# A change to a kernel

A Trainium2 kernel in raw Bass. Each change is traced through the code before it is run; then its result is given, and at the end why.

## The inputs

From the reference program:

~~~python
D_MODEL = 1024
BATCH = 1
SEQ = 1024
DEPTH = 1
DEC_BATCH = 8
DEC_SEQ = 16
PAST_LEN = 1024
CHUNK = 64
D_RNN = 1024
N_LRU_BLOCKS = 16
LRU_BLOCK = D_RNN // N_LRU_BLOCKS
CONV_W = 4
LRU_C = 8.0
SB_HEADS = 4
SB_HEAD_DIM = 128
SB_WIDTH = SB_HEADS * SB_HEAD_DIM
Q_BLOCK = 128
KEY_BLOCK = 128
ML_HEADS = 4
ML_QK_DIM = 64
ML_V_DIM = 128
ML_QK_WIDTH = ML_HEADS * ML_QK_DIM
ML_V_WIDTH = ML_HEADS * ML_V_DIM
N_BRANCH = 3
N_EXPERTS = 32
TOP_K = 4
D_FF = 512
SWIGLU_LIMIT = 7.0
SWIGLU_ALPHA = 1.702
MAX_GROUP_BLOCK = 1024
D_PLE = 256
DN_ALPHA = (2 * DEPTH) ** 0.25
DN_BETA = (8 * DEPTH) ** -0.25
LN_EPS = 1e-5
IN_WIDTHS = (D_RNN, D_RNN, SB_WIDTH, SB_WIDTH, SB_WIDTH, ML_QK_WIDTH, ML_QK_WIDTH,
             ML_V_WIDTH, ML_V_WIDTH, ML_HEADS, ML_HEADS, N_BRANCH * D_MODEL)
N_IN = sum(IN_WIDTHS)
F_GATE_OFF = sum(IN_WIDTHS[:10])
F32 = jnp.float32
kernel_name = 'hybrid_streaming_encoder_step'
~~~

The reference program's inputs, by name, type and shape:

~~~text
x_prompt: float32 [1, 1024, 1024]
x_sample: float32 [8, 16, 1024]
cache_sb_k: float32 [1, 8, 1024, 4, 128]
cache_sb_v: float32 [1, 8, 1024, 4, 128]
state_conv: float32 [1, 8, 3, 1024]
state_lru: float32 [1, 8, 1024]
state_mlstm_c: float32 [1, 8, 4, 64, 128]
state_mlstm_n: float32 [1, 8, 4, 64]
state_mlstm_m: float32 [1, 8, 4]
p_prompt: float32 [1, 1, 1024, 256]
p_sample: float32 [1, 8, 16, 256]
w_in: float32 [1, 1024, 8200]
b_in: float32 [1, 8200]
conv_w: float32 [1, 4, 1024]
conv_b: float32 [1, 1024]
lru_wr: float32 [1, 16, 64, 64]
lru_br: float32 [1, 1024]
lru_wi: float32 [1, 16, 64, 64]
lru_bi: float32 [1, 1024]
lru_lambda: float32 [1, 1024]
ml_norm_g: float32 [1, 512]
w_pa: float32 [1, 1024, 1024]
w_pb: float32 [1, 512, 1024]
w_pc: float32 [1, 512, 1024]
w_out: float32 [1, 1024, 1024]
ln1_g: float32 [1, 1024]
ln1_b: float32 [1, 1024]
router_w: float32 [1, 1024, 32]
router_b: float32 [1, 32]
exp_w1: float32 [1, 32, 1024, 1024]
exp_b1: float32 [1, 32, 1024]
exp_w2: float32 [1, 32, 512, 1024]
exp_b2: float32 [1, 32, 1024]
ple_w: float32 [1, 256, 1024]
ple_gate_w: float32 [1, 1024, 1024]
ple_gate_b: float32 [1, 1024]
ln2_g: float32 [1, 1024]
ln2_b: float32 [1, 1024]
~~~

## The kernel

This version passes the check below. Parts that the changes do not touch are left out, as marked.

~~~python
from contextlib import ExitStack, contextmanager
import numpy as np
import concourse.bass as bass
from concourse import mybir
F32 = mybir.dt.float32
I32 = mybir.dt.int32
U32 = mybir.dt.uint32
F32R = mybir.dt.float32r
ALU = mybir.AluOpType
ACT = mybir.ActivationFunctionType
AX_X = mybir.AxisListType.X
P = 128
D = 1024
DT = D // P
# ... lines 15 to 17 left out
T = TP + TS
# ... lines 19 to 28 left out
NE, TOPK, FF = 32, 4, 512
# ... lines 30 to 39 left out
SLOTS = 192
NSLOT = T * TOPK + NE * SLOTS
MAXBLK = NSLOT // SLOTS
# ... lines 43 to 47 left out
    def sem(name):
        owned.append(nc.alloc_semaphore(name))
        return owned[-1]
# ... lines 51 to 53 left out
def banks(nc, ctx):
    return [ctx.enter_context(nc.psum_tensor(f"bank{i}", [P, 512], F32)) for i in range(8)]
def stage_constants(nc, g):
    with ExitStack() as ctx:
        sem = ctx.enter_context(stage_semaphores(nc))
        rows = ctx.enter_context(nc.sbuf_tensor("vector_rows", [P, P], F32))
        state_rows = ctx.enter_context(nc.sbuf_tensor("state_rows", [32, D], F32))
# ... lines 61 to 72 left out
        loads = [
            (rows[V_BIN:V_BIN + 40, :], g.b_in[0, 0:5120].rearrange("(r p) -> r p", p=P)),
            (rows[V_BMG:V_BMG + 24, :], g.b_in[0, O_MG:O_MG + 3072].rearrange("(r p) -> r p", p=P)),
            (rows[V_CW:V_CW + 32, :], g.conv_w[0].rearrange("j (r p) -> (j r) p", p=P)),
            (rows[V_CB:V_CB + 8, :], g.conv_b[0].rearrange("(r p) -> r p", p=P)),
            (rows[V_BR:V_BR + 8, :], g.lru_br[0].rearrange("(r p) -> r p", p=P)),
            (rows[V_BI:V_BI + 8, :], g.lru_bi[0].rearrange("(r p) -> r p", p=P)),
            (rows[V_LAM:V_LAM + 8, :], g.lru_lambda[0].rearrange("(r p) -> r p", p=P)),
# ... lines 81 to 88 left out
        def _(pool):
            fills = ((g.ident, 0.0), (g.tri_neg, -1.0), (g.ones, 1.0), (g.neg_ones, -1.0),
# ... lines 91 to 96 left out
            pool.affine_select(out=g.ident[:], in_=g.ident[:], compare_op=ALU.not_equal, fill=1.0,
# ... lines 98 to 118 left out
        def _(pe):
            pe.wait_ge(ident_ready, 1)
            pe.wait_ge(rows_in, 16 * len(loads))
            nc.tensor.transpose(g.bank[0][:, 0:P], rows[:], g.ident[:]).then_inc(turned, 1)
            for m in range(DT):
                last = nc.tensor.transpose(g.bank[1][:, m * 32:(m + 1) * 32],
                                           state_rows[:, m * P:(m + 1) * P], g.ident[0:32, 0:32])
# ... lines 126 to 152 left out
def stage_transpose_x(nc, g, xT):
    with ExitStack() as ctx:
        sem = ctx.enter_context(stage_semaphores(nc))
        x = ctx.enter_context(nc.sbuf_tensor("x_tokens", [P, NT, D], F32))
# ... lines 157 to 168 left out
        def _(pe):
            for n, (i, q) in enumerate(units):
# ... lines 171 to 173 left out
                for k in range(4):
                    last = nc.tensor.transpose(g.bank[n % 8][:, k * P:(k + 1) * P],
                                               x[:, i, (4 * q + k) * P:(4 * q + k + 1) * P], g.ident[:])
                last.then_inc(turned, 1)
        def move(eng, copy, parity):
            for n, (i, q) in enumerate(units):
# ... lines 180 to 189 left out
def stage_lru(nc, g, xT):
    with ExitStack() as ctx:
        sem = ctx.enter_context(stage_semaphores(nc))
        def sb(name, shape):
            return ctx.enter_context(nc.sbuf_tensor(name, shape, F32))
# ... lines 195 to 209 left out
        outrow = sb("state_out_rows", [36, D])
# ... lines 211 to 258 left out
        def _(pool):
# ... lines 260 to 264 left out
            for r, w in enumerate((g.lru_wr, g.lru_wi)):
# ... lines 266 to 270 left out
        def _(pe):
            def project(w, bank0):
                for k in range(DT):
                    for c, (lo, hi) in enumerate(CHUNKS):
# ... lines 275 to 277 left out
            def gates(m):
                pe.wait_ge(ua_ready, m + 1)
                for c, (lo, hi) in enumerate(CHUNKS):
# ... lines 281 to 303 left out
            for half in range(2):
                for k in range(4):
                    last = nc.tensor.transpose(g.bank[6 + half][0:36, k * P:(k + 1) * P],
                                               pack[:, 4 * half + k, :], g.ident[:])
                last.then_inc(pack_turned, 1)
        @block.scalar
        def _(act):
            def lru_gates(m):
                for c, (lo, hi) in enumerate(CHUNKS):
# ... lines 313 to 325 left out
            for m in range(DT):
# ... lines 327 to 338 left out
                for c, (lo, hi) in enumerate(CHUNKS):
# ... lines 340 to 409 left out
def stage_sb_project(nc, g, xT, qT, kT, v_tok):
    with ExitStack() as ctx:
        sem = ctx.enter_context(stage_semaphores(nc))
        def sb(name, shape):
            return ctx.enter_context(nc.sbuf_tensor(name, shape, F32))
# ... lines 415 to 431 left out
        def _(sp):
            for s, off in enumerate((O_SK, O_SV, O_SQ)):
# ... lines 434 to 438 left out
                if s == 0:
                    sp.dma_start(bias[:].rearrange("p a n -> p (a n)"),
                                 g.b_in[0:1, O_SK:O_SK + 1024].broadcast_to([P, 1024])).then_inc(bias_in, 16)
# ... lines 442 to 452 left out
        def _(pe):
            def turn_k(i):
# ... lines 455 to 457 left out
                for h in range(H):
                    last = nc.tensor.transpose(g.bank[6 + i % 2][:, h * P:(h + 1) * P],
                                               k_tok[:, i % 2, h * P:(h + 1) * P], g.ident[:])
# ... lines 461 to 518 left out
def stage_sb_prompt(nc, g, qT, kT, v_tok):
# ... lines 520 to 527 left out
    with ExitStack() as ctx:
        sem = ctx.enter_context(stage_semaphores(nc))
        def sb(name, shape):
            return ctx.enter_context(nc.sbuf_tensor(name, shape, F32))
# ... lines 532 to 552 left out
        def zb(n, lo=0):
# ... lines 554 to 668 left out
def stage_sb_sample(nc, g, qT, kT, v_tok):
# ... lines 670 to 672 left out
    with ExitStack() as ctx:
        sem = ctx.enter_context(stage_semaphores(nc))
        def sb(name, shape):
            return ctx.enter_context(nc.sbuf_tensor(name, shape, F32))
# ... lines 677 to 719 left out
        def _(pe):
            def turn(n, b):
# ... lines 722 to 726 left out
                for h in range(H):
                    last = nc.tensor.transpose(g.bank[4 + t % 4][:, h * P:(h + 1) * P],
                                               kc[:, f % KR, r, h * P:(h + 1) * P], g.ident[:])
# ... lines 730 to 795 left out
        def _(dve):
            mask = g.strict_s[:].unsqueeze(1).broadcast_to([P, H, P])
# ... lines 798 to 863 left out
def stage_ml_project(nc, g, xT, m):
    with ExitStack() as ctx:
        sem = ctx.enter_context(stage_semaphores(nc))
        def sb(name, shape):
            return ctx.enter_context(nc.sbuf_tensor(name, shape, F32))
# ... lines 869 to 913 left out
        def _(sp):
# ... lines 915 to 922 left out
            sp.dma_start(m.norm_g[:], g.ml_norm_g.broadcast_to([P, 512])).then_inc(norm_in, 16)
            for s, off in enumerate((O_MV, O_MO, O_MQ)):
# ... lines 925 to 931 left out
                if s == 0:
                    sp.dma_start(bias[:].rearrange("p a n -> p (a n)"),
                                 g.b_in[0:1, O_MV:O_MV + 1024].broadcast_to([P, 1024])).then_inc(bias_in, 16)
# ... lines 935 to 954 left out
        def _(pe):
# ... lines 956 to 964 left out
            def turn_gates():
                pe.wait_ge(rows_exp, 1)
                for q, row in enumerate((m.ig, lf2, m.fg, ig2)):
                    for i in range(NT):
                        col = (q * NT + i) * H
                        last = nc.tensor.transpose(g.bank[6][:, col:col + H], row[:, i * P:(i + 1) * P],
                                                   g.ident[0:H, 0:H])
# ... lines 972 to 1010 left out
            for i in range(NT):
# ... lines 1012 to 1014 left out
                for pair in range(2):
                    last = nc.tensor.transpose(g.bank[6 + i // 2 % 2][:, off + pair * P:off + (pair + 1) * P],
                                               m.kT[:, pair, i * P:(i + 1) * P], g.ident[:])
# ... lines 1018 to 1020 left out
        def _(dve):
# ... lines 1022 to 1045 left out
            for n, (o, a, c) in enumerate(zip(parts(lf2), parts(m.w), (m_prev[:, 0:8], m_prev[:, 8:16]))):
                nc.vector.tensor_tensor(o, a, c.unsqueeze(2).broadcast_to(list(a.shape)), ALU.add)
            for o, a, c in zip(parts(ig2), parts(m.ig), (w_end[:, 0:8], w_end[:, 8:16])):
                link(nc.vector.tensor_tensor(o, a, c.unsqueeze(2).broadcast_to(list(a.shape)), ALU.add))
# ... lines 1050 to 1063 left out
            nc.vector.tensor_copy(m.cols[:].rearrange("p q i h -> p (q i h)"), g.bank[6][:, 0:4 * NT * H]
# ... lines 1065 to 1074 left out
        def _(act):
            n = 0
            for lo, hi in CHUNKS:
                act.wait_ge(prod, n + 1)
                for a, row in enumerate((m.ig, m.fg)):
# ... lines 1080 to 1114 left out
def stage_mlstm(nc, g, m, ycT):
    U, S_IN, E_M, G_W = range(4)
    A = HD + 1
    with ExitStack() as ctx:
        sem = ctx.enter_context(stage_semaphores(nc))
        def sb(name, shape):
            return ctx.enter_context(nc.sbuf_tensor(name, shape, F32))
# ... lines 1122 to 1185 left out
        def _(pool):
# ... lines 1187 to 1198 left out
            for i in range(NT):
                if i >= 2:
                    pool.wait_ge(c_prod, i - 1)
                pool.tensor_tensor(kg[:, i % 2].rearrange("p (h d) -> p h d", h=H),
                                   m.k_tok[:, i, :].rearrange("p (h d) -> p h d", h=H),
                                   m.cols[:, G_W, i, :].unsqueeze(2).broadcast_to([P, H, QD]),
# ... lines 1205 to 1211 left out
        def _(pe):
            def scores(i):
                cols = slice(i * P, (i + 1) * P)
# ... lines 1215 to 1217 left out
                for h in range(H):
                    out = g.bank[0][:, h * P:(h + 1) * P]
                    nc.tensor.matmul(out, g.sel[:, h, :], m.w[:, cols], start=True, stop=False)
                    last = nc.tensor.matmul(out, g.ident[:], mask[:], start=False, stop=True)
# ... lines 1222 to 1224 left out
                for h in range(H):
                    last = nc.tensor.matmul(g.bank[1][:, h * P:(h + 1) * P], m.kT[:, h // 2, cols],
                                            m.qz[:, h, cols], start=True, stop=True)
                last.then_inc(s_bank, 1)
            scores(0)
            for i in range(NT):
                cols = slice(i * P, (i + 1) * P)
# ... lines 1232 to 1240 left out
                for h in range(H):
                    out = g.bank[2 + h // 2][:, (h % 2) * A:(h % 2 + 1) * A]
                    if i < NT - 1:
                        last = nc.tensor.matmul(out, m.qz[:, h, cols], c_state[:, h // 2, :], start=True, stop=True)
# ... lines 1245 to 1281 left out
            for i in range(NT):
# ... lines 1283 to 1285 left out
                for h in range(H):
                    last = nc.tensor.transpose(g.bank[2 + i % 2][:, h * P:(h + 1) * P],
                                               hc[:, i, h * P:(h + 1) * P], g.ident[:])
                last.then_inc(yc_turned, 1)
        @block.scalar
        def _(act):
            for i in range(NT):
# ... lines 1293 to 1295 left out
                for h in range(H):
                    last = nc.scalar.activation(dexp[:, h, :], g.bank[0][:, h * P:(h + 1) * P], ACT.Exp,
                                                bias=m.cols[:, U, i, h:h + 1])
# ... lines 1299 to 1302 left out
                for h in range(H):
                    last = nc.scalar.activation(inter[:, h, :], g.bank[2 + h // 2][:, (h % 2) * A:(h % 2 + 1) * A],
                                                ACT.Copy, scale=m.cols[:, S_IN, i, h:h + 1])
# ... lines 1306 to 1313 left out
        def _(dve):
# ... lines 1315 to 1326 left out
            for i in range(NT):
# ... lines 1328 to 1348 left out
                link(nc.vector.tensor_tensor(den[:, 0], den[:, 1], m.cols[:, E_M, i, :], ALU.max))
                link(nc.vector.reciprocal(den[:, 2], den[:, 0]))
                link(nc.vector.tensor_tensor(hc[:, i, :].rearrange("p (h e) -> p h e", h=H), num[:, :, 0:HD],
                                             den[:, 2].unsqueeze(2).broadcast_to([P, H, HD]), ALU.mult))
# ... lines 1353 to 1372 left out
def stage_mix(nc, g, xT, yT):
# ... lines 1374 to 1377 left out
    with ExitStack() as ctx:
        sem = ctx.enter_context(stage_semaphores(nc))
        def sb(name, shape, dt=F32):
            return ctx.enter_context(nc.sbuf_tensor(name, shape, dt))
# ... lines 1382 to 1406 left out
        def _(sp):
            w_in_t = g.w_in[0].rearrange("(k p) n -> p k n", p=P)
            for j, (r, m) in enumerate(PAIRS):
                if j >= WR:
                    sp.wait_ge(w_split, j - WR + 1)
                sp.dma_start(wg[:, j % WR], w_in_t[:, :, O_MG + r * D + m * P:O_MG + r * D + (m + 1) * P]
# ... lines 1413 to 1418 left out
                for half, done in enumerate((yb_done, yc_done)):
# ... lines 1420 to 1424 left out
        def _(pe):
            for n, (r, m, c) in enumerate(units):
# ... lines 1427 to 1456 left out
        def _(act):
# ... lines 1458 to 1466 left out
            for n, (r, m, c) in enumerate(units):
# ... lines 1468 to 1477 left out
        def _(dve):
# ... lines 1479 to 1488 left out
            for n, (r, m, c) in enumerate(units):
# ... lines 1490 to 1498 left out
        def _(pool):
            for n, (r, m, c) in enumerate(units):
# ... lines 1501 to 1505 left out
def stage_out(nc, g, mixT, x1T):
    R = 3
    with ExitStack() as ctx:
        sem = ctx.enter_context(stage_semaphores(nc))
        def sb(name, shape):
            return ctx.enter_context(nc.sbuf_tensor(name, shape, F32))
        w = sb("w_out_sb", [P, DT, D])
        x = sb("x_residual", [P, R, D])
        norm = sb("ln1_scale_shift", [P, 2, D])
        zero = sb("zero_row", [1, D])
# ... lines 1516 to 1537 left out
        def _(sp):
# ... lines 1539 to 1542 left out
            sp.dma_start(w[:, :, 512:D], wv[:, :, 512:D]).then_inc(w_second, 16)
            for i in range(NT):
# ... lines 1545 to 1549 left out
                if i == 0:
                    for a, v in enumerate((g.ln1_g, g.ln1_b)):
                        sp.dma_start(norm[:, a, :], v.broadcast_to([P, D])).then_inc(norm_in, 16)
        @block.tensor
        def _(pe):
            def turn(i):
                pe.wait_ge(x1_ready, i + 1)
                for half in range(2):
# ... lines 1558 to 1560 left out
                    for k in range(4):
                        last = nc.tensor.transpose(g.bank[4 + n % 4][:, k * P:(k + 1) * P],
                                                   x[:, i % R, (4 * half + k) * P:(4 * half + k + 1) * P], g.ident[:])
# ... lines 1564 to 1636 left out
def stage_route(nc, g, x1T):
    R = 3
    with ExitStack() as ctx:
        sem = ctx.enter_context(stage_semaphores(nc))
        def sb(name, shape, dt=F32):
            return ctx.enter_context(nc.sbuf_tensor(name, shape, dt))
# ... lines 1643 to 1647 left out
        top_f = sb("top8_index_f", [P, NT, TOPK])
        eid = sb("expert_ids", [P, NE])
        one_hot = sb("one_hot", [P, NT, TOPK, NE])
        picked = sb("picked", [P, NT, NE])
        rank = sb("rank", [P, NT, NE])
        before = sb("picked_before_tile", [P, NT + 1, NE])
        blocks = sb("blocks", [P, 4, NE])
        gsum = sb("gate_sum", [P, NT, 1])
        dest_f = sb("dest_f", [P, NT * TOPK])
        bid = sb("block_ids", [P, MAXBLK])
        cmp = sb("block_compare", [P, MAXBLK, NE])
        ctl_f = sb("control_f", [P, 1 + MAXBLK])
        code = sb("pick_codes", [P, NT, TOPK], I32)
        dest = sb("pick_slots", [P, NT * TOPK], I32)
        fill = sb("unused_slots", [P, NSLOT // 64], I32)
        wg = sb("ple_gate_w_sb", [P, DT, D])
        wp = sb("ple_w_sb", [P, 2, D])
        bg = sb("ple_gate_bias", [P, D])
        p_tok = sb("p_tokens", [P, NT, PLE])
        pT = sb("pT", [P, 2, T])
        x1 = sb("x1_rows", [P, R, D])
# ... lines 1669 to 1694 left out
        def _(sp):
            sp.dma_start(rw[:], g.router_w[0].rearrange("(k p) e -> p k e", p=P)).then_inc(rw_in, 16)
            sp.dma_start(rb[:], g.router_b.broadcast_to([P, NE])).then_inc(rw_in, 16)
# ... lines 1698 to 1702 left out
            sp.dma_start(bg[:], g.ple_gate_b.broadcast_to([P, D])).then_inc(w_in, 16)
            sp.wait_ge(ids_ready, 1)
            sp.dma_start(g.table_d.rearrange("(p c) o -> p (c o)", p=64), fill[0:64, :]).then_inc(fill_out, 16)
# ... lines 1706 to 1710 left out
        def _(pool):
            pool.memset(fill[:], T * TOPK).then_inc(ids_ready, 1)
            pool.iota(code[:], pattern=[[P * TOPK, NT], [1, TOPK]], base=0, channel_multiplier=TOPK)
            pool.iota(eid[:], pattern=[[1, NE]], base=0, channel_multiplier=0, allow_small_or_imprecise_dtypes=True)
            pool.iota(bid[:], pattern=[[1, MAXBLK]], base=0, channel_multiplier=0,
# ... lines 1716 to 1719 left out
            for i in range(NT):
                for k in range(TOPK):
                    c = i * TOPK + k
                    pool.indirect_dma_start(
                        out=g.table_d, out_offset=bass.IndirectOffsetOnAxis(ap=dest[:, c:c + 1], axis=0),
                        in_=code[:, i, k:k + 1], in_offset=None).then_inc(scattered, 16)
            pool.wait_ge(scattered, 16 * NT * TOPK)
        @block.tensor
        def _(pe):
# ... lines 1729 to 1735 left out
            for i in range(NT):
                if i >= 4:
                    pe.wait_ge(p_moved, i // 2 - 1)
                for k in range(2):
                    last = nc.tensor.transpose(g.bank[6 + i // 2 % 2][:, (k * 2 + i % 2) * P:(k * 2 + i % 2 + 1) * P],
                                               p_tok[:, i, k * P:(k + 1) * P], g.ident[:])
# ... lines 1742 to 1745 left out
            for n, (i, half) in enumerate(units):
# ... lines 1747 to 1755 left out
                cols = slice(half * 512, (half + 1) * 512)
                for k in range(DT):
                    nc.tensor.matmul(gate[:], x1T[:, k, i * P:(i + 1) * P], wg[:, k, cols], start=(k == 0),
                                     stop=(k == DT - 1))
                for k in range(2):
                    last = nc.tensor.matmul(proj[:], pT[:, k, i * P:(i + 1) * P], wp[:, k, cols], start=(k == 0),
# ... lines 1762 to 1764 left out
        def _(act):
# ... lines 1766 to 1773 left out
            for n, (i, half) in enumerate(units):
# ... lines 1775 to 1782 left out
        def _(dve):
# ... lines 1784 to 1805 left out
            def pick():
                dve.wait_ge(logit_prod, 1)
                link(nc.vector.tensor_tensor(lg[:], g.bank[0][:, 0:NT * NE].rearrange("p (i e) -> p i e", i=NT),
                                             rb[:].unsqueeze(1).broadcast_to([P, NT, NE]), ALU.add))
# ... lines 1810 to 1815 left out
                link(nc.vector.tensor_copy(top_f[:], top_i[:, :, 0:TOPK]))
                nc.vector.tensor_tensor(g.gates[:].rearrange("p (i k) -> p i k", k=TOPK), top[:, :, 0:TOPK],
                                        top[:, :, 0:1].broadcast_to([P, NT, TOPK]),
# ... lines 1819 to 1821 left out
                link(nc.vector.tensor_tensor(flat, eid[:].unsqueeze(1).broadcast_to([P, NT * TOPK, NE]),
                                             top_f[:].rearrange("p i k -> p (i k)").unsqueeze(2).broadcast_to(
                                                 [P, NT * TOPK, NE]), ALU.is_equal))
# ... lines 1825 to 1828 left out
                gv = g.gates[:].rearrange("p (i k) -> p i k", k=TOPK)
                link(nc.vector.tensor_reduce(gsum[:], gv, AX_X, ALU.add))
                link(nc.vector.reciprocal(gsum[:], gsum[:]))
                nc.vector.tensor_tensor(gv, gv, gsum[:].broadcast_to([P, NT, TOPK]), ALU.mult)
            def place():
# ... lines 1834 to 1844 left out
                for j in range(1, T // SLOTS):
                    link(nc.vector.scalar_tensor_tensor(out=nblk, in0=count_e, scalar=float(j * SLOTS), in1=nblk,
# ... lines 1847 to 1849 left out
                link(nc.vector.tensor_scalar(base, base, float(SLOTS), None, ALU.mult))
                link(nc.vector.tensor_tensor(rank[:], rank[:], base.unsqueeze(1).broadcast_to([P, NT, NE]), ALU.add))
                for k in range(TOPK):
# ... lines 1853 to 1856 left out
                link(nc.vector.tensor_tensor(cmp[:], upto.unsqueeze(1).broadcast_to([P, MAXBLK, NE]),
                                             bid[:].unsqueeze(2).broadcast_to([P, MAXBLK, NE]), ALU.is_le))
# ... lines 1859 to 1866 left out
                if n < len(units):
                    add_bias(n)
                if n == 7:
                    place()
                if n:
                    add_residual(n - 1)
def stage_experts(nc, g):
    S0, S1 = P, SLOTS - P
    ROWS = ((0, S0), (S0, S1))
    HF = FF // 2
    OUTS = ((6, 1, 0), (7, 1, 1), (4, 0, 0), (5, 0, 1))
    with ExitStack() as ctx:
        sem = ctx.enter_context(stage_semaphores(nc))
        def sb(name, shape, dt=F32):
            return ctx.enter_context(nc.sbuf_tensor(name, shape, dt))
        w1 = sb("expert_w1", [P, 2, DT, 2, HF])
        w2 = sb("expert_w2", [P, FT, D])
        w1_lo = sb("expert_w1_low", [P, 2, DT, 2, HF], F32R)
# ... lines 1885 to 1895 stand in the diff
        gt = sb("gate_part", [P, 2, SLOTS])
        up = sb("up_part", [P, 2, SLOTS])
        low = sb("low_part_and_bias", [P, 2, 2, SLOTS])
        act_t = sb("expert_act", [P, 2, SLOTS])
        act_hi = sb("expert_act_high", [P, FT, SLOTS], F32R)
# ... lines 1901 to 1913 stand in the diff
        t_high = sem("e_t_high")
        t_moved = sem("e_t_moved")
        w1_high = sem("e_w1_high")
        w1_split = sem("e_w1_split")
        w1_last_split = sem("e_w1_last_split")
        w1_all_split = sem("e_w1_all_split")
        w2_high = sem("e_w2_high")
        w2_split = sem("e_w2_split")
        h_ready = sem("e_h_ready")
        h_free = sem("e_h_free")
        low_ready = sem("e_low_ready")
        gate_sum = sem("e_gate_sum")
        clipped = sem("e_clipped")
        up_step = sem("e_up_step")
        sig_ready = sem("e_sig_ready")
        glu_step = sem("e_glu_step")
        act_ready = sem("e_act_ready")
        act_high = sem("e_act_high")
        act_split = sem("e_act_split")
        y_ready = sem("e_y_ready")
        y_free = sem("e_y_free")
# ... lines 1935 to 1937 left out
        def full_turns(eng):
            return eng.value_load(g.ctl[0:1, 0:1], min_val=T * TOPK // SLOTS // 2 - 1, max_val=MAXBLK // 2 - 1)
        def each_block(eng, step):
            last = full_turns(eng)
            with eng.Fori(0, last, 1) as it:
                for par in range(2):
                    step(2 * it + par, par, 2)
            for par in range(2):
                step(2 * last + par, par, 1 - par)
        def expert_of(eng, n):
            return eng.value_load(g.ctl[0:1, bass.ds(n + 1, 1)], min_val=0, max_val=NE - 1)
        def w1_chunk(tile, f):
            return tile[:, f // 2, :, :, f % 2 * P:(f % 2 + 1) * P]
        @block.sync
        def _(sp):
            def load_w1(e, pair):
                src = g.exp_w1[0][bass.ds(e, 1)].rearrange("o (k p) n -> p (o k) n", p=P)
                for part in range(2):
                    lo = part * FF + pair * HF
                    sp.dma_start(w1[:, pair, :, part, :], src[:, :, lo:lo + HF]).then_inc(w1_in[pair], 16)
# ... lines 1958 to 1965 stand in the diff
            e = expert_of(sp, 0)
            load_w1(e, 0)
# ... lines 1968 to 1974 stand in the diff
            sp.wait_ge(w1_all_split, 1)
            load_w1(e, 1)
            def step(n, par, ahead):
                if ahead:
# ... lines 1979 to 1992 stand in the diff
            def wait(semaphore, value):
# ... lines 1994 to 2003 stand in the diff
                wait(idx_ready, 2 * n + 2)
                for r, (lo, rows) in enumerate(ROWS):
                    pool.indirect_dma_start(
# ... lines 2007 to 2016 stand in the diff
                                   w1_chunk(w1_hi, FT - 1).bitcast(F32), ALU.subtract).then_inc(w1_last_split, 1)
# ... lines 2018 to 2040 stand in the diff
                pool.nop().then_inc(y_left, 1)
            each_block(pool, step)
        @block.tensor
        def _(pe):
            def turn_rows(m, q):
                pe.wait_ge(xg_in, 32 * m + 32)
                pe.wait_ge(t_moved, 4 * m + q + 1)
                for k in range(2):
# ... lines 2049 to 2056 stand in the diff
            pe.wait_ge(b1_in, 32)
# ... lines 2058 to 2064 stand in the diff
                n4 = 4 * n
                for f in range(FT):
                    if f < FT - 1:
                        pe.wait_ge(w1_split, 3 * n + f + 1)
                    else:
                        pe.wait_ge(w1_last_split, n + 1)
                    pe.wait_ge(h_free, n4 + f + 1)
                    if f == 1:
                        pe.wait_ge(y_free, n4 + 4)
                    for part in range(2):
                        out = g.bank[2 + f % 2 * 2 + part]
                        for k in range(DT):
                            if f == 0 and part == 0 and k % 2 == 0:
                                pe.wait_ge(t_moved, n4 + k // 2 + 3)
                            hi, lo = (w1_chunk(tile, f)[:, k, part, :] for tile in (w1_hi, w1_lo))
                            nc.tensor.matmul(out[:, 0:2 * SLOTS], hi, xgT[:, par, k].rearrange("p a s -> p (a s)"),
                                             start=(k == 0), stop=(k == DT - 1), skip_group_check=True)
                            last = nc.tensor.matmul(out[:, 0:SLOTS], lo, xgT[:, par, k, 0, :], start=False,
                                                    stop=(k == DT - 1), skip_group_check=True)
                    last.then_inc(h_ready, 1)
                    if ahead:
                        turn_rows(n + 1, f)
                for f in range(FT):
                    pe.wait_ge(w2_split, n4 + f + 1)
                    pe.wait_ge(act_split, n4 + f + 1)
                    for bank, r, half in OUTS:
                        lo, rows = ROWS[r]
                        if f == 0 and bank == 4:
                            pe.wait_ge(h_free, n4 + 6)
                        out, cols = g.bank[bank][0:rows, :], slice(half * 512, (half + 1) * 512)
                        a_hi, a_lo = act_hi[:, f, lo:lo + rows], act_lo[:, f, lo:lo + rows]
                        nc.tensor.matmul(out, a_hi, w2_hi[:, f, cols], start=(f == 0), stop=False)
                        nc.tensor.matmul(out, a_hi, w2_lo[:, f, cols], start=False, stop=False)
                        last = nc.tensor.matmul(out, a_lo, w2_hi[:, f, cols], start=False, stop=(f == FT - 1))
                        if f == FT - 1:
                            last.then_inc(y_ready, 1)
            each_block(pe, step)
        @block.scalar
        def _(act):
            def w1_high_part(f, m):
                act.wait_ge(w1_in[f // 2], 32 * m + 32)
                nc.scalar.copy(w1_chunk(w1_hi, f), w1_chunk(w1, f)).then_inc(w1_high, 1)
# ... lines 2107 to 2113 stand in the diff
                    for q in range(4):
                        rows_high_part(0, 0, q)
            def step(n, par, ahead):
                n4 = 4 * n
                for f in range(FT):
                    act.wait_ge(h_ready, n4 + f + 1)
                    act.wait_ge(b1_picked, n + 1)
                    for part in range(2):
                        last = nc.scalar.activation(low[:, f % 2, part, :],
                                                    g.bank[2 + 2 * (f % 2) + part][:, SLOTS:2 * SLOTS],
                                                    ACT.Identity, bias=b1[:, par, part * FT + f:part * FT + f + 1])
                    last.then_inc(low_ready, 1)
                    act.wait_ge(clipped, n4 + f + 1)
                    nc.scalar.activation(low[:, f % 2, 0, :], gt[:, f % 2, :], ACT.Sigmoid,
                                         scale=1.702).then_inc(sig_ready, 1)
                    act.wait_ge(w2_in, 32 * n + 32)
                    nc.scalar.copy(w2_hi[:, f, :], w2[:, f, :]).then_inc(w2_high, 1)
                    act.wait_ge(act_ready, n4 + f + 1)
                    nc.scalar.copy(act_hi[:, f, :], act_t[:, f % 2, :]).then_inc(act_high, 1)
                    if ahead:
                        rows_high_part(1 - par, n + 1, f)
                if ahead:
                    for f in range(FT):
                        w1_high_part(f, n + 1)
            each_block(act, step)
        @block.vector
        def _(dve):
            def w1_low_part(f, m4):
                dve.wait_ge(w1_high, m4 + f + 1)
                nc.vector.tensor_tensor(w1_chunk(w1_lo, f), w1_chunk(w1, f), w1_chunk(w1_hi, f).bitcast(F32),
                                        ALU.subtract).then_inc(w1_split, 1)
# ... lines 2145 to 2152 stand in the diff
            for f in range(FT - 1):
                w1_low_part(f, 0)
                if f == 0:
                    for q in range(4):
                        rows_low_part(0, 0, q)
            def step(n, par, ahead):
                n4 = 4 * n
                e = expert_of(dve, n)
                nc.vector.tensor_copy(b1[:, par, :], b1T[:, bass.ds(e, 1), :].rearrange("p o f -> p (o f)")
                                      ).then_inc(b1_picked, 1)
                dve.wait_ge(b1_picked, n + 1)
                for f in range(FT):
                    s = f % 2
                    dve.wait_ge(h_ready, n4 + f + 1)
                    gate, lift = g.bank[2 + 2 * s], g.bank[3 + 2 * s]
                    dve.wait_ge(low_ready, n4 + f + 1)
                    nc.vector.tensor_tensor(gt[:, s, :], gate[:, 0:SLOTS], low[:, s, 0, :], ALU.add
                                            ).then_inc(gate_sum, 1)
                    nc.vector.tensor_tensor(up[:, s, :], lift[:, 0:SLOTS], low[:, s, 1, :], ALU.add
# ... lines 2172 to 2179 left out
                    nc.vector.scalar_tensor_tensor(out=up[:, s, :], in0=up[:, s, :], scalar=1.0, in1=gt[:, s, :],
                                                   op0=ALU.add, op1=ALU.mult).then_inc(glu_step, 1)
                    dve.wait_ge(glu_step, n4 + f + 1)
                    dve.wait_ge(sig_ready, n4 + f + 1)
                    nc.vector.tensor_tensor(act_t[:, s, :], up[:, s, :], low[:, s, 0, :],
                                            ALU.mult).then_inc(act_ready, 1)
                    dve.wait_ge(w2_high, n4 + f + 1)
                    nc.vector.tensor_tensor(w2_lo[:, f, :], w2[:, f, :],
                                            w2_hi[:, f, :].bitcast(F32), ALU.subtract).then_inc(w2_split, 1)
                    dve.wait_ge(act_high, n4 + f + 1)
                    nc.vector.tensor_tensor(act_lo[:, f, :], act_t[:, s, :], act_hi[:, f, :].bitcast(F32),
                                            ALU.subtract).then_inc(act_split, 1)
                    if ahead:
                        rows_low_part(1 - par, n + 1, f)
                if ahead:
                    for f in range(FT - 2):
                        w1_low_part(f, n4 + 4)
                dve.wait_ge(y_left, n + 1)
# ... lines 2198 to 2206 stand in the diff
def stage_combine(nc, g):
    with ExitStack() as ctx:
        sem = ctx.enter_context(stage_semaphores(nc))
        def sb(name, shape):
            return ctx.enter_context(nc.sbuf_tensor(name, shape, F32))
        res = sb("residual", [P, NT, D])
        rows = sb("expert_rows", [P, NT, TOPK, D])
        norm = sb("ln2_scale_shift", [P, 2, D])
        stats = sb("ln2_stats", [P, NT, 2, 6])
        mv = sb("ln2_mean_var", [P, NT, 2])
        shift = sb("ln2_shift", [P, NT, 1])
        norm_in = sem("k_norm_in")
        res_in = [sem(f"k_res_in{i}") for i in range(NT)]
        rows_in = [sem(f"k_rows_in{i}") for i in range(NT)]
        first_ready = sem("k_first_ready")
        first_added = sem("k_first_added")
        added = sem("k_added")
        stat_ready = sem("k_stat_ready")
# ... lines 2225 to 2231 left out
        y_out = sem("k_y_out")
        block = ctx.enter_context(nc.Block())
        @block.sync
        def _(sp):
            for i in range(NT):
                sp.dma_start(res[:, i, :], g.residual_d[i]).then_inc(res_in[i], 16)
                sp.dma_start(rows[:, i], g.y_d[i * P * TOPK:(i + 1) * P * TOPK, :].rearrange(
                    "(p k) d -> p k d", k=TOPK)).then_inc(rows_in[i], 16)
                if i == 0:
                    for a, v in enumerate((g.ln2_g, g.ln2_b)):
                        sp.dma_start(norm[:, a, :], v.broadcast_to([P, D])).then_inc(norm_in, 16)
            yp = g.o_y_p[0].rearrange("(i p) d -> i p d", p=P)
            for i in range(NT):
                sp.wait_ge(y_ready, i + 1)
                dst = yp[i] if i < NT - 1 else g.o_y_s.rearrange("b t d -> (b t) d")
                sp.dma_start(dst, res[:, i, :]).then_inc(y_out, 16)
            sp.wait_ge(y_out, 16 * NT)
        @block.vector
        def _(dve):
            def add_rows(i):
                dve.wait_ge(first_added, i + 1)
                for k in range(1, TOPK):
                    c = i * TOPK + k
                    nc.vector.scalar_tensor_tensor(out=res[:, i, :], in0=rows[:, i, k, :], scalar=g.gates[:, c:c + 1],
                                                   in1=res[:, i, :], op0=ALU.mult, op1=ALU.add).then_inc(added, 1)
                    dve.wait_ge(added, (TOPK - 1) * i + k)
# ... lines 2258 to 2278 left out
        def _(pool):
            def add_first(i):
                pool.wait_ge(first_ready, i + 1)
                pool.wait_ge(res_in[i], 16)
                pool.tensor_tensor(res[:, i, :], res[:, i, :], rows[:, i, 0, :], ALU.add
# ... lines 2284 to 2292 left out
        def _(act):
            def gate_first(i):
                act.wait_ge(rows_in[i], 16)
                nc.scalar.activation(rows[:, i, 0, :], rows[:, i, 0, :], ACT.Copy,
                                     scale=g.gates[:, i * TOPK:i * TOPK + 1]).then_inc(first_ready, 1)
# ... lines 2298 to 2306 left out
def build_program(nc, i, o):
    g = Shared()
    (g.x_prompt, g.x_sample, g.cache_k, g.cache_v, g.state_conv, g.state_lru, g.state_c, g.state_n,
     g.state_m, g.p_prompt, g.p_sample, g.w_in, g.b_in, g.conv_w, g.conv_b, g.lru_wr, g.lru_br,
     g.lru_wi, g.lru_bi, g.lru_lambda, g.ml_norm_g, g.w_pa, g.w_pb, g.w_pc, g.w_out, g.ln1_g, g.ln1_b,
     g.router_w, g.router_b, g.exp_w1, g.exp_b1, g.exp_w2, g.exp_b2, g.ple_w, g.ple_gate_w,
# ... lines 2313 to 2316 left out
    g.x1_d = nc.dram_tensor("x1_scratch", (T + 1, D), F32).ap()
    g.residual_d = nc.dram_tensor("residual_scratch", (NT, P, D), F32).ap()
    g.table_d = nc.dram_tensor("slot_table_scratch", (NSLOT, 1), I32).ap()
    g.y_d = nc.dram_tensor("expert_rows_scratch", (T * TOPK, D), F32).ap()
    with ExitStack() as ctx:
        def sb(name, shape, dt=F32):
            return ctx.enter_context(nc.sbuf_tensor(name, shape, dt))
        g.bank = banks(nc, ctx)
        g.ident, g.eps = sb("ident", [P, P]), sb("ln_eps", [P, 1])
        g.gates = sb("expert_gates", [P, NT * TOPK])
        g.ctl = sb("loop_control", [P, 1 + MAXBLK], I32)
        with ExitStack() as trunk:
            def tb(name, shape):
                return trunk.enter_context(nc.sbuf_tensor(name, shape, F32))
# ... lines 2331 to 2342 left out
            with ExitStack() as early:
# ... lines 2344 to 2354 left out
                with ExitStack() as recur:
                    def rb(name, shape):
                        return recur.enter_context(nc.sbuf_tensor(name, shape, F32))
# ... lines 2358 to 2360 left out
                    m.w, m.cols = rb("ml_w_row", [H, T]), rb("ml_cols", [P, 4, NT, H])
                    m.s_old, m.norm_g = rb("ml_s_old", [P, H, 16]), rb("ml_norm", [P, 512])
                    with ExitStack() as rows:
                        m.ig = rows.enter_context(nc.sbuf_tensor("ml_ig_row", [H, T], F32))
                        m.fg = rows.enter_context(nc.sbuf_tensor("ml_fg_row", [H, T], F32))
# ... lines 2366 to 2373 left out
def kernel(**inputs):
    import concourse.bacc as bacc
    from concourse.bass_utils import run_bass_kernel_spmd
    names = ("x_prompt", "x_sample", "cache_sb_k", "cache_sb_v", "state_conv", "state_lru", "state_mlstm_c",
             "state_mlstm_n", "state_mlstm_m", "p_prompt", "p_sample", "w_in", "b_in", "conv_w", "conv_b",
             "lru_wr", "lru_br", "lru_wi", "lru_bi", "lru_lambda", "ml_norm_g", "w_pa", "w_pb", "w_pc", "w_out",
             "ln1_g", "ln1_b", "router_w", "router_b", "exp_w1", "exp_b1", "exp_w2", "exp_b2", "ple_w",
             "ple_gate_w", "ple_gate_b", "ln2_g", "ln2_b")
    shapes = ((1, TP, D), (NB, LS, D), (1, 1, TP, H, HD), (1, 1, TP, H, HD), (1, 1, CW - 1, D), (1, 1, D),
              (1, 1, H, QD, HD), (1, 1, H, QD), (1, 1, H), (1, NB, LS, H, HD), (1, NB, LS, H, HD),
              (1, NB, CW - 1, D), (1, NB, D), (1, NB, H, QD, HD), (1, NB, H, QD), (1, NB, H))
# ... lines 2385 to 2388 left out
    outs = [nc.dram_tensor(f"out_{n}", shape, F32, kind="ExternalOutput").ap() for n, shape in enumerate(shapes)]
# ... lines 2390 to 2392 left out
~~~

## The check

Each version is built for the chip and then run in the instruction-level simulator with its race detector on. The run must end, and the outputs must be finite and agree with the reference within bounds. A version can fail by a data race, a semaphore race, a deadlock, NaN or inf, wrong values, a read of memory that it has not written, or a refusal by the build. The simulator fills memory that was never written with NaN and refuses most reads of bytes that still belong to an earlier tile.

## Change 1, to the kernel above

~~~diff
--- before.py
+++ after.py
@@ -1885,11 +1885,12 @@
         w2_lo = sb("expert_w2_low", [P, FT, D], F32R)
         w1_hi = sb("expert_w1_high", [P, 2, DT, 2, HF], F32R)
         w2_hi = sb("expert_w2_high", [P, FT, D], F32R)
-        b2 = sb("expert_b2", [P, 2, D])
+        b2 = sb("expert_b2", [P, D])
         b1T = sb("expert_b1T", [P, NE, DT])
         b1 = sb("expert_b1", [P, 2, DT])
+        table = sb("slot_table", [P, MAXBLK, 2], I32)
         code = sb("slot_codes", [P, 2], I32)
-        out_code = sb("slot_codes_out", [P, 2, 2], I32)
+        out_code = sb("slot_codes_out", [P, 2], I32)
         idx = sb("slot_tokens", [P, 2], I32)
         xg = sb("slot_rows", [P, 2, D])
         xgT = sb("slot_rowsT", [P, 2, DT, 2, SLOTS], F32R)
@@ -1901,13 +1902,21 @@
         act_lo = sb("expert_act_low", [P, FT, SLOTS], F32R)
         y = sb("expert_y", [P, 2, D])
         b1_rows = y[:, 0, 0:2 * P].rearrange("p (a c) -> p a c", a=2)
+        table_rows = y[0:MAXBLK, 1, 0:SLOTS]
+        table_f = y[0:MAXBLK, 1, SLOTS:2 * SLOTS]
         b1_in = sem("e_b1_in")
+        table_in = sem("e_table_in")
+        table_cast = sem("e_table_cast")
+        table_turned = sem("e_table_turned")
+        table_ready = sem("e_table_ready")
+        rows_cleared = sem("e_rows_cleared")
+        code_ready = sem("e_code_ready")
         idx_ready = sem("e_idx_ready")
         codes_kept = sem("e_codes_kept")
         b1_turned = sem("e_b1_turned")
         b1_moved = sem("e_b1_moved")
         b1_picked = sem("e_b1_picked")
-        idx_in, xg_in, y_out = (sem(f"e_{n}") for n in ("idx_in", "xg_in", "y_out"))
+        xg_in, y_out, b2_in = (sem(f"e_{n}") for n in ("xg_in", "y_out", "b2_in"))
         w1_in = [sem(f"e_w1_in{pair}") for pair in range(2)]
         w2_in = sem("e_w2_in")
         t_ready = sem("e_t_ready")
@@ -1958,8 +1967,10 @@
             def load_w2(e):
                 sp.dma_start(w2[:], g.exp_w2[0][bass.ds(e, 1)].rearrange("o (k p) n -> p (o k) n", p=P)
                              ).then_inc(w2_in, 16)
-            def load_b2(e, par):
-                sp.dma_start(b2[:, par, :], g.exp_b2[0][bass.ds(e, 1)].broadcast_to([P, D])).then_inc(w2_in, 16)
+            def load_b2(e):
+                sp.dma_start(b2[:], g.exp_b2[0][bass.ds(e, 1)].broadcast_to([P, D])).then_inc(b2_in, 16)
+            sp.dma_start(table_rows.bitcast(I32), g.table_d.rearrange("(b s) o -> b (s o)", s=SLOTS)
+                         ).then_inc(table_in, 16)
             for half in range(2):
                 sp.dma_start(b1_rows[:, half, :], g.exp_b1[0].rearrange("e (f p) -> (e f) p", p=P)
                              [half * P:(half + 1) * P, :]).then_inc(b1_in, 16)
@@ -1968,7 +1979,7 @@
             sp.wait_ge(xg_in, 32)
             load_w1(e, 1)
             load_w2(e)
-            load_b2(e, 0)
+            load_b2(e)
             e = expert_of(sp, 1)
             sp.wait_ge(w1_split, 2)
             load_w1(e, 0)
@@ -1979,14 +1990,16 @@
                     e = expert_of(sp, n + 1)
                     sp.wait_ge(w2_split, 4 * n + 4)
                     load_w2(e)
-                    sp.wait_ge(y_free, 4 * n + 4)
-                    load_b2(e, 1 - par)
                 if ahead == 2:
-                    e = expert_of(sp, n + 2)
+                    e2 = expert_of(sp, n + 2)
                     sp.wait_ge(w1_split, 3 * n + 5)
-                    load_w1(e, 0)
+                    load_w1(e2, 0)
+                if ahead:
+                    sp.wait_ge(y_free, 4 * n + 8)
+                    load_b2(e)
+                if ahead == 2:
                     sp.wait_ge(w1_all_split, n + 2)
-                    load_w1(e, 1)
+                    load_w1(e2, 1)
             each_block(sp, step)
         @block.gpsimd
         def _(pool):
@@ -1994,10 +2007,9 @@
                 pool.wait_ge(semaphore, value)
                 pool.nop().then_inc(waits_passed, 1)
             def gather(n):
-                for r, (lo, rows) in enumerate(ROWS):
-                    pool.dma_start(code[0:rows, r:r + 1],
-                                   g.table_d[bass.ds(n * SLOTS + lo, rows)]).then_inc(idx_in, 16)
-                wait(idx_in, 32 * n + 32)
+                pool.tensor_copy(code[:], table[:, bass.ds(n, 1), :].rearrange("p o r -> p (o r)")
+                                 ).then_inc(code_ready, 1)
+                wait(code_ready, n + 1)
                 for r, (lo, rows) in enumerate(ROWS):
                     pool.tensor_scalar(idx[0:rows, r:r + 1], code[0:rows, r:r + 1], -1.5, 0.25, ALU.add,
                                        ALU.mult).then_inc(idx_ready, 1)
@@ -2007,10 +2019,10 @@
                         out=xg[0:rows, r, :], out_offset=None, in_=g.x1_d,
                         in_offset=bass.IndirectOffsetOnAxis(ap=idx[0:rows, r:r + 1], axis=0)
                     ).then_inc(xg_in, 16)
-            def keep_codes(n, par):
-                for r, (lo, rows) in enumerate(ROWS):
-                    pool.tensor_copy(out_code[0:rows, par, r:r + 1], code[0:rows, r:r + 1]).then_inc(codes_kept, 1)
-                wait(codes_kept, 2 * n + 2)
+            def keep_codes(n):
+                pool.tensor_copy(out_code[:], table[:, bass.ds(n, 1), :].rearrange("p o r -> p (o r)")
+                                 ).then_inc(codes_kept, 1)
+                wait(codes_kept, n + 1)
             def w1_last_low_part(m):
                 wait(w1_high, 4 * m + FT)
                 pool.tensor_tensor(w1_chunk(w1_lo, FT - 1), w1_chunk(w1, FT - 1),
@@ -2018,23 +2030,27 @@
                 wait(w1_last_split, m + 1)
                 wait(w1_split, 3 * m + 3)
                 pool.nop().then_inc(w1_all_split, 1)
+            pool.memset(table[:], T * TOPK).then_inc(rows_cleared, 1)
+            wait(rows_cleared, 1)
+            pool.memset(xg[S1:P, 1, :], 0.0).then_inc(rows_cleared, 1)
+            wait(rows_cleared, 2)
             pool.nop().then_inc(y_left, 1)
+            pool.wait_ge(table_ready, 2)
             gather(0)
             pool.wait_ge(t_ready, 4)
-            keep_codes(0, 0)
             gather(1)
             w1_last_low_part(0)
             def step(n, par, ahead):
                 if ahead:
                     wait(t_ready, 4 * n + 8)
-                    keep_codes(n + 1, 1 - par)
                     if ahead == 2:
                         gather(n + 2)
                     w1_last_low_part(n + 1)
+                keep_codes(n)
                 wait(y_free, 4 * n + 8)
                 for r, (lo, rows) in enumerate(ROWS):
                     pool.indirect_dma_start(
-                        out=g.y_d, out_offset=bass.IndirectOffsetOnAxis(ap=out_code[0:rows, par, r:r + 1], axis=0),
+                        out=g.y_d, out_offset=bass.IndirectOffsetOnAxis(ap=out_code[0:rows, r:r + 1], axis=0),
                         in_=y[0:rows, r, :], in_offset=None, bounds_check=T * TOPK - 1, oob_is_err=False
                     ).then_inc(y_out, 16)
                 wait(y_out, 32 * n + 32)
@@ -2049,8 +2065,8 @@
                     for r, (lo, rows) in enumerate(ROWS):
                         f = 2 * q + k
                         last = nc.tensor.transpose(
-                            g.bank[q % 2][:, k * SLOTS + lo:k * SLOTS + lo + rows],
-                            xg[0:rows, r, f * P:(f + 1) * P], g.ident[0:rows, 0:rows])
+                            g.bank[q % 2][:, (2 * k + r) * P:(2 * k + r + 1) * P],
+                            xg[:, r, f * P:(f + 1) * P], g.ident[:])
                 last.then_inc(t_ready, 1)
             for s, credits in ((t_moved, 2), (h_free, 2), (y_free, 4)):
                 nc.tensor.nop().then_inc(s, credits)
@@ -2058,7 +2074,13 @@
             for half in range(2):
                 last = nc.tensor.transpose(g.bank[2][:, half * P:(half + 1) * P], b1_rows[:, half, :], g.ident[:])
             last.then_inc(b1_turned, 1)
+            pe.wait_ge(table_cast, 1)
+            for r, (lo, rows) in enumerate(ROWS):
+                nc.tensor.transpose(g.bank[3 + r][0:rows, 0:MAXBLK], table_f[:, lo:lo + rows],
+                                    g.ident[0:MAXBLK, 0:MAXBLK]).then_inc(table_turned, 1)
             pe.wait_ge(b1_moved, 1)
+            pe.wait_ge(table_ready, 2)
+            pe.wait_ge(rows_cleared, 2)
             for q in range(4):
                 turn_rows(0, q)
             def step(n, par, ahead):
@@ -2107,7 +2129,7 @@
             def rows_high_part(par, m, q):
                 act.wait_ge(t_ready, 4 * m + q + 1)
                 nc.scalar.copy(xgT[:, par, 2 * q:2 * q + 2, 0, :],
-                               g.bank[q % 2][:, 0:2 * SLOTS].rearrange("p (k s) -> p k s", k=2)).then_inc(t_high, 1)
+                               g.bank[q % 2][:].rearrange("p (k s) -> p k s", k=2)[:, :, 0:SLOTS]).then_inc(t_high, 1)
             for f in range(FT):
                 w1_high_part(f, 0)
                 if f == 0:
@@ -2145,8 +2167,15 @@
             def rows_low_part(par, m, q):
                 dve.wait_ge(t_high, 4 * m + q + 1)
                 hi, lo = (xgT[:, par, 2 * q:2 * q + 2, a, :] for a in range(2))
-                nc.vector.tensor_tensor(lo, g.bank[q % 2][:, 0:2 * SLOTS].rearrange("p (k s) -> p k s", k=2),
+                nc.vector.tensor_tensor(lo, g.bank[q % 2][:].rearrange("p (k s) -> p k s", k=2)[:, :, 0:SLOTS],
                                         hi.bitcast(F32), ALU.subtract).then_inc(t_moved, 1)
+            dve.wait_ge(table_in, 16)
+            nc.vector.tensor_copy(table_f, table_rows.bitcast(I32)).then_inc(table_cast, 1)
+            dve.wait_ge(rows_cleared, 1)
+            for r, (lo, rows) in enumerate(ROWS):
+                dve.wait_ge(table_turned, r + 1)
+                nc.vector.tensor_copy(table[0:rows, :, r], g.bank[3 + r][0:rows, 0:MAXBLK]
+                                      ).then_inc(table_ready, 1)
             dve.wait_ge(b1_turned, 1)
             nc.vector.tensor_copy(b1T[:].rearrange("p e f -> p (e f)"), g.bank[2][:, 0:2 * P]).then_inc(b1_moved, 1)
             dve.wait_ge(b1_moved, 1)
@@ -2198,9 +2227,11 @@
                 for u, (bank, r, half) in enumerate(OUTS):
                     rows = ROWS[r][1]
                     dve.wait_ge(y_ready, n4 + u + 1)
+                    if u == 0:
+                        dve.wait_ge(b2_in, 16 * n + 16)
                     cols = slice(half * 512, (half + 1) * 512)
                     nc.vector.tensor_tensor(y[0:rows, r, cols], g.bank[bank][0:rows, :],
-                                            b2[0:rows, par, cols], ALU.add).then_inc(y_free, 1)
+                                            b2[0:rows, cols], ALU.add).then_inc(y_free, 1)
                 if ahead:
                     w1_low_part(FT - 2, n4 + 4)
             each_block(dve, step)
~~~

### Trace

1. Hunks in diff order.
   - 1885: `b2` goes from [P, 2, D] to [P, D]; `table` [P, MAXBLK, 2] I32 is new; `out_code` goes from [P, 2, 2] to [P, 2].
   - 1901: `table_rows` and `table_f` are views of `y`; semaphores `e_table_*`, `e_rows_cleared`, `e_code_ready`, `e_b2_in` are new; `idx_in` is removed.
   - 1958: `load_b2` loses its parity and increments `b2_in` instead of `w2_in`; a load of the whole slot table is added.
   - 1968, 1979: SP calls `load_b2(e)`; in the step the b2 load moves after the first w1 load, behind `y_free >= 4n+8`.
   - 1994, 2007: `gather` and `keep_codes` copy from `table` instead of DRAM or `code`.
   - 2018: Pool clears `table` and the unused part of `xg`, waits for `table_ready`, and calls `keep_codes(n)` inside step n.
   - 2049, 2058: PE turns full 128-row tiles into 512 columns of banks 0 and 1; it turns the table into banks 3 and 4.
   - 2107, 2145: ACT and DVE read banks 0 and 1 with a 256-column pitch; DVE casts and moves the table.
   - 2198: DVE waits for `b2_in` and reads the single `b2`.

2. Sizes. T*TOPK is 4608 (T = 1152), NSLOT = 4608 + 32*192 = 10752, MAXBLK = 56. `table` adds 448 bytes a partition, `b2` gives back 4096 and `out_code` 8. SBUF use shrinks.

3. Does the table path read unwritten bytes? SP writes `y[0:56, 1, 0:192]` and posts `table_in` 16. DVE waits for 16 and casts into columns 192 to 383, with `table_cast`. PE waits for `table_cast` and turns [56, 128] and [56, 64] against `g.ident[0:MAXBLK, 0:MAXBLK]` into banks 3 and 4, with 56 columns each. DVE waits for `table_turned` 1 and 2 and writes `table[0:rows, :, r]`. Partitions 64 to 127 of column r = 1 hold 4608 from the memset, which `dve.wait_ge(rows_cleared, 1)` places first. All bytes have a writer. Codes up to 4608 are below 2^24, which the Trainium skill gives as the exact range for integers in the Vector engine's fp32 datapath.

4. Do banks 3 and 4 collide with later use? PE waits for `table_ready` 2 before `turn_rows(0, q)`, so DVE has finished reading both before any expert matmul. Bank 2 is covered by `b1_moved`. DVE reads bank 3 while PE may write bank 4; these are different banks.

5. Does `y` get its first result while the views are live? DVE writes `y` only after its own waits for `table_turned` 2 and `b1_turned`, so PE has finished with `table_f` and `b1_rows`, and the cast that read `table_rows` completed before PE began. Closed.

6. Do the full-row transposes read NaN? For r = 1, partitions 64 to 127 of `xg` are zeroed and PE waits for `rows_cleared` 2; the gather fills 0 to 63. Rows r = 0 are all gathered. Output columns are (2k+r)*128, that is 0, 128, 256, 384, a full 512-column bank. ACT and DVE take pitch 256, columns 0 to 191, so slot 128 is at column 128. This agrees with the slot order.

7. Pool codes. `gather(0)`: `code_ready` 1, wait 1; then `idx_ready` 2, wait 2. `gather(1)` follows `t_ready` 4, so block 0's gather DMA has finished with `idx`. In step n, `gather(n+2)` follows `t_ready >= 4n+8`, which covers block n+1's gather. `keep_codes(n)` posts one increment a step and waits for n+1: 1 at n = 0, 56 at n = 55. The single `out_code` is rewritten only after the preceding step's `wait(y_out, ...)`. The index reaches at most 2*27+1 = 55, inside the table.

8. Startup order. Pool waits for `table_ready` 2; DVE needs `table_in`, `rows_cleared` 1 and `table_turned`; PE needs `b1_in` 32 and `table_cast`. SP issues the table and b1 loads before its own `sp.wait_ge(xg_in, 32)`. No circle here.

9. `b2` single buffer. SP waits for `y_free >= 4n+8`: 4 credits plus 4(n+1) adds, so block n's last read of `b2` has completed. DVE waits for `b2_in` 16n+16: 16 at n = 0, 32 at n = 1. The buffer itself is ordered.

10. Which waits went with the old `w2_in` increments? Before, each block gave 16 from `load_w2` and 16 from `load_b2`, total 32, and ACT has `act.wait_ge(w2_in, 32 * n + 32)` ahead of `nc.scalar.copy(w2_hi[:, f, :], w2[:, f, :])`. After, `load_w2` is still one `dma_start` with `.then_inc(w2_in, 16)`, and `load_b2` posts to `b2_in`. The ACT hunk covers old lines 2107 to 2113 and changes only the bank view; the next hunk begins at 2145 in the vector block. So the ACT wait stands with its 32 per block. Could another increment fill the gap? With the diff hunks, every line of the sync block is printed, and the only one posting to `w2_in` is in `load_w2`.

11. Run of block 0. SP calls `load_w2(e)` once in the prologue: `w2_in` reaches 16. ACT at n = 0, f = 0 passes `h_ready` 1, posts `low_ready`, does the sigmoid, then waits for `w2_in` 32. The next `load_w2` is in SP's `step(0)` behind `sp.wait_ge(w2_split, 4 * n + 4)`, that is 4. `w2_split` comes from DVE after `dve.wait_ge(w2_high, n4 + f + 1)`, and `w2_high` comes from the ACT copy behind the blocked wait. `w2_split` stays 0, so SP never issues the second load and `w2_in` stays at 16.

12. Is block 0 always followed by another? `full_turns` has minimum 4608//192//2 - 1 = 11, so step 0 runs in the loop with `ahead` 2 and SP does meet the `w2_split` wait. With no later load either, 32 would still not be reached. PE also stops at `w2_split` 1, and Pool at `y_free` 8 or earlier.

13. Remaining places. `b2_in` and `y_free` would count correctly once reached. The moved SP load order adds no earlier wait: before step 0, SP needs `xg_in` 32, `w1_split` 2 and `w1_all_split` 1, none of which depends on `w2_in`.

14. Weighing. The table path, the cleared rows and the reused buffers close on their semaphores. The one fault is certain on every schedule: ACT waits for 32 on a semaphore that holds 16, and the only further increment depends on ACT. The forecast is a hang in the first block of the expert stage, with no race met before it.

Verdict before the run: it deadlocks (chance of passing: 3 in 100).

### Result

The version deadlocked.

~~~text
DeadlockException: Deadlock detected!
simulate(): machine quiescent with 17 timeline(s) still parked — deadlock:
  Core 0: DVE waits for ACT, ACT waits for SP, SP waits for DVE.
  The program has branches, so an instruction said to be still to come may never run.
  Core 0: DVE is stuck at I-12885 (TensorTensor, kernel.py:2216): e_w2_high (Sem125) is 0 and must be >= 1. ACT I-12526 (TensorCopy, kernel.py:2152) would add 1, but ACT is stuck at it; 15 more instructions would add to
~~~

## Trying a fix

Step 11 already found this. DVE's reported `e_w2_high` at 0, needing 1, is the increment of ACT's `w2_hi` copy, held by `act.wait_ge(w2_in, 32 * n + 32)`. Since `load_b2` posts to `b2_in`, that wait must count 16 per block.

~~~diff
--- before.py
+++ after.py
@@ -2149,5 +2149,5 @@
                     nc.scalar.activation(low[:, f % 2, 0, :], gt[:, f % 2, :], ACT.Sigmoid,
                                          scale=1.702).then_inc(sig_ready, 1)
-                    act.wait_ge(w2_in, 32 * n + 32)
+                    act.wait_ge(w2_in, 16 * n + 16)
                     nc.scalar.copy(w2_hi[:, f, :], w2[:, f, :]).then_inc(w2_high, 1)
                     act.wait_ge(act_ready, n4 + f + 1)
~~~

`load_w2` now supplies exactly 16 per block. The next load follows `w2_split` 4n+4, which DVE posts only after ACT's last copy of block n, so no early increment can satisfy the wait. `b2` keeps its own wait on DVE and its reload follows `y_free` 4n+8. The remaining risk is a fault hidden behind the hang, in the `table` codes, the 256-column pitch or the new SP order; recounting those finds none, so a pass is likely. Chance of passing: 91 in 100.

The patched version passed the check.

The run confirms that 16 per block is the right count for ACT's wait, and that the table path, the cleared rows and the single `b2` pass together; the patched version was not run on a chip. The patch cures the fault and gives up no part of the change. Posting `load_b2` to `w2_in` again would also restore 32 per block, but it would tie ACT's copy to the b2 load once more, and DVE's `dve.wait_ge(b2_in, 16 * n + 16)` would have to go, since nothing would then raise `b2_in`.

## Why change 1 failed

A wait for at least a count has to be reachable from increments that do not themselves depend on that wait; this follows from the semaphore arithmetic in the code. Before the change, `load_w2` and `load_b2` both posted to `w2_in`, so 32 per block meant that both had landed, and DVE's read of `b2` was covered through ACT's wait. A chip would hang too, since no instruction outside the circle raises `w2_in` past 16.

The trace in hindsight. The forecast was right, by the cause the message reports. Step 10 found the stale 32 and step 11 decided the case by following the semaphore round the circle.

Step 12 is false in "PE also stops at `w2_split` 1". PE stops earlier, no later than `turn_rows(1, 2)` at f = 2: that call needs `t_moved` 7, and only the 2 credits and block 0's 4 increments are there, since DVE posts the next one after the blocked `dve.wait_ge(w2_high, n4 + f + 1)`. The verdict does not rest on this. Step 13 holds for the waits before step 0 that it lists. Inside the step the moved b2 wait, `y_free, 4 * n + 8`, now precedes `load_w1(e2, 1)`, but in the failing version SP blocks at `w2_split` before it.

Step 10 inferred the ACT line unchanged from the hunk limits; the result bears it out. The patched version leaves the table path, cleared rows and single `b2` of steps 3 to 9 as they were and passes, which settles those doubts for the simulator.

To carry over. When a change moves one of several loads off a shared semaphore, recount the increments per round and rescale every wait on the old semaphore, on all engines, including those that the diff does not show.
